# A change to a kernel

A Trainium2 kernel in raw Bass. Each change is traced through the code before it is run; then its result is given, and at the end why.

## The inputs

From the reference program:

~~~python
D_MODEL = 1024
BATCH = 1
SEQ = 256
DEPTH = 1
NSA_HEADS = 8
NSA_KV_GROUPS = 2
NSA_HPG = NSA_HEADS // NSA_KV_GROUPS
NSA_HEAD_DIM = 64
CMP_LEN = 32
CMP_STRIDE = 16
CMP_HIDDEN = 256
SEL_BLOCK = 64
SEL_TOP_N = 16
N_LOCAL_SEL = 2
WINDOW = 512
Q_BLOCK = 128
RET_HEADS = 4
RET_QK_DIM = 128
RET_V_DIM = 256
RET_CHUNK = 128
ROPE_BASE = 10000.0
REL_BUCKETS = 32
REL_MAX_DIST = 128
N_GROUPS = 4
EXPERTS_PER_GROUP = 8
N_EXPERTS = N_GROUPS * EXPERTS_PER_GROUP
EXPERT_TOP_K = 2
EXPERT_FF = 256
EPS = 1e-6
NSA_Q_W = NSA_HEADS * NSA_HEAD_DIM
NSA_KV_W = NSA_KV_GROUPS * NSA_HEAD_DIM
RET_QK_W = RET_HEADS * RET_QK_DIM
RET_V_W = RET_HEADS * RET_V_DIM
SPLITS = (NSA_Q_W, 6 * NSA_KV_W, 3 * NSA_HEADS, RET_QK_W, RET_QK_W, RET_V_W, RET_V_W, D_MODEL, D_MODEL)
IN_PROJ_W = NSA_Q_W + 6 * NSA_KV_W + 3 * NSA_HEADS + 2 * RET_QK_W + 2 * RET_V_W + 2 * D_MODEL
kernel_name = 'hybrid_nsa_retention_hmoe_block'
_drawn_inputs = setup_inputs
def setup_inputs(seed: int = 0) -> dict:
    key = jax.random.key(seed)
    ks = jax.random.split(key, 24)
    f32 = jnp.float32
    def nrm(k, shape, scale):
        return jax.random.normal(k, shape, f32) * scale
    D = D_MODEL
    return {
        'x': nrm(ks[0], (BATCH, SEQ, D), 1.0),
        'rel_bias': nrm(ks[1], (REL_BUCKETS, NSA_HEADS), 0.5),
        'norm_mix': 1.0 + nrm(ks[2], (DEPTH, D), 0.01),
        'w_in': nrm(ks[3], (DEPTH, D, IN_PROJ_W), D ** -0.5),
        'cmp_pos_k': nrm(ks[4], (DEPTH, CMP_LEN, NSA_HEAD_DIM), 0.1),
        'cmp_k_w1': nrm(ks[5], (DEPTH, CMP_LEN * NSA_HEAD_DIM, CMP_HIDDEN), (CMP_LEN * NSA_HEAD_DIM) ** -0.5),
        'cmp_k_w2': nrm(ks[6], (DEPTH, CMP_HIDDEN, NSA_HEAD_DIM), CMP_HIDDEN ** -0.5),
        'cmp_pos_v': nrm(ks[7], (DEPTH, CMP_LEN, NSA_HEAD_DIM), 0.1),
        'cmp_v_w1': nrm(ks[8], (DEPTH, CMP_LEN * NSA_HEAD_DIM, CMP_HIDDEN), (CMP_LEN * NSA_HEAD_DIM) ** -0.5),
        'cmp_v_w2': nrm(ks[9], (DEPTH, CMP_HIDDEN, NSA_HEAD_DIM), CMP_HIDDEN ** -0.5),
        'ret_norm': 1.0 + nrm(ks[10], (DEPTH, RET_V_W), 0.01),
        'w_nsa_up': nrm(ks[11], (DEPTH, NSA_Q_W, D), NSA_Q_W ** -0.5),
        'w_ret_up': nrm(ks[12], (DEPTH, RET_V_W, D), RET_V_W ** -0.5),
        'w_out': nrm(ks[13], (DEPTH, D, D), D ** -0.5),
        'norm_ffn': 1.0 + nrm(ks[14], (DEPTH, D), 0.01),
        'w_router_group': nrm(ks[15], (DEPTH, D, N_GROUPS), D ** -0.5),
        'b_router_group': nrm(ks[16], (DEPTH, N_GROUPS), 0.01),
        'w_router_expert': nrm(ks[17], (DEPTH, D, N_EXPERTS), D ** -0.5),
        'b_router_expert': nrm(ks[18], (DEPTH, N_EXPERTS), 0.01),
        'moe_w_gate': nrm(ks[19], (DEPTH, N_EXPERTS, D, EXPERT_FF), D ** -0.5),
        'moe_w_up': nrm(ks[20], (DEPTH, N_EXPERTS, D, EXPERT_FF), D ** -0.5),
        'moe_w_down': nrm(ks[21], (DEPTH, N_EXPERTS, EXPERT_FF, D), EXPERT_FF ** -0.5),
        'norm_final': 1.0 + nrm(ks[22], (D,), 0.01),
    }
def setup_inputs(seed=0):
    import zlib
    import numpy as np
    out = dict(_drawn_inputs(seed))
    spreads = {}
    factors = {'norm_mix': 3.205,
     'cmp_pos_k': 23.311,
     'ret_norm': 37.26,
     'b_router_group': 40.152,
     'b_router_expert': 32.336,
     'norm_final': 180.055,
     'cmp_pos_v': 63.527,
     'norm_ffn': 8.0}
    for name, (base, spread) in spreads.items():
        noise = np.random.default_rng([zlib.crc32(name.encode()), seed]).standard_normal(out[name].shape)
        drawn = base * np.exp(spread * noise) if base else spread * noise
        out[name] = jnp.asarray(drawn.astype(out[name].dtype))
    for name, factor in factors.items():
        out[name] = (out[name] * factor).astype(out[name].dtype)
    return out
~~~

## The kernel

This version passes the check below. Parts that the changes do not touch are left out, as marked.

~~~python
from contextlib import ExitStack
import numpy as np
import concourse.bass as bass
from concourse import mybir
F32 = mybir.dt.float32
U32 = mybir.dt.uint32
ALU = mybir.AluOpType
ACT = mybir.ActivationFunctionType
AX = mybir.AxisListType.X
P = 128
D, S = 1024, 256
KT = D // P
TT = S // P
HEADS, GROUPS, HD = 8, 2, 64
PAIRS = HEADS // 2
CMP_LEN, CMP_STRIDE, CMP_HID = 32, 16, 256
NCMP = (S - CMP_LEN) // CMP_STRIDE + 1
NC16 = 16
BUCKETS, MAX_DIST = 32, 128
RH, RQ, RV = 4, 128, 256
NG, EPG, NE, FF = 4, 8, 32, 256
# ... lines 22 to 28 stand in the diff
NEG = -1e30
COLS = dict(q=0, kv=512, ga=1280, qr=1304, kr=1816, vr=2328, gr=3352, gate_a=4376, gate_r=5400)
SLOT = KT * 512
NSLOT = 4
PARTS0 = 4
# ... lines 34 to 40 left out
def shape_tables():
# ... lines 42 to 47 left out
    ident = np.eye(P, dtype=np.float32)
    pos = np.arange(S, dtype=np.float32)
    half = RQ // 2
    inv = (np.float32(10000.0) ** (-np.arange(half, dtype=np.float32) / np.float32(half))).astype(np.float32)
    ang = (pos[:, None] * inv[None, :]).astype(np.float32)
# ... lines 53 to 63 left out
    io = np.broadcast_to(np.arange(NE, dtype=np.float32), (P, NE))
    tri = (np.arange(P)[:, None] < np.arange(P)[None, :]).astype(np.float32)
    fold = np.tile(np.eye(C, dtype=np.float32), (P // C, 1))
    packed = np.concatenate([ident, ident[::-1], mc, hm, io, rot, dec, tri, fold], 1)
# ... lines 68 to 71 left out
C_IO = C_HM + HEADS
C_ROT = C_IO + NE
# ... lines 74 to 76 left out
C_END = C_FOLD + C
BLOCKS = ["kv0", "kv1", "q", "qr", "kr", "w1k", "vr0", "w1v", "vr1", "gr0", "gr1",
          "ga0", "ga1", "gb0", "gb1", "upn", "upr0", "upr1", "out0"]
JOBS = (["vecT"] + [f"xT{i}" for i in range(4)]
# ... lines 81 to 88 left out
END_JOBS = [("out0", 4), ("out1", 5), ("out2", 6), ("x2T00", 0), ("x2T01", 1), ("out3", 7), ("x2T10", 2), ("route0", 3),
            ("x2T11", 0), ("route1", 1), ("pos", 2)]
BATCH_C = ["GU0.c", "GU1.c", "T0.c", "GU2.c", "T1.c", "GU3.c", "T2.c", "T3.c", "WT.c", "G0.n", "G1.n"]
SEG = dict(first=["G0.n", "G1.n"],
           body=BATCH_C + ["O0.c", "O1.c"],
           last=BATCH_C + ["GU0.n", "GU1.n", "T0.n", "T1.n", "O0.c", "O1.c", "GU2.n", "GU3.n", "T2.n", "T3.n",
                           "WT.n", "O0.n", "O1.n"])
SEG_BANK0 = dict(first=BATCH_C.index("G0.n") % 4, body=0, last=0)
SEG_N = {s: [sum((i + SEG_BANK0[s]) % 4 == b for i in range(len(js))) for b in range(4)] for s, js in SEG.items()}
ROUND_N = [SEG_N["first"][b] + (NB - 2) * SEG_N["body"][b] + SEG_N["last"][b] for b in range(4)]
NBANK = 8
PLACE = {j: (i % NBANK, i // NBANK) for i, j in enumerate(JOBS)}
LAST_N = [len(range(b, len(JOBS), NBANK)) for b in range(NBANK)]
for _job, _b in END_JOBS:
    PLACE[_job] = (_b, LAST_N[_b])
# ... lines 104 to 107 left out
def build(nc, a, out):
    with ExitStack() as ctx:
        def sb(name, shape, dt=F32):
            return ctx.enter_context(nc.sbuf_tensor(name, shape, dt))
        def sem(name):
            return ctx.enter_context(nc.semaphore(name))
        bank = [ctx.enter_context(nc.psum_tensor(f"bank{i}", [P, 512], F32)) for i in range(NBANK)]
        full = [sem(f"full{i}") for i in range(NBANK)]
        emptied = [sem(f"emptied{i}") for i in range(NBANK)]
        def ps(job):
            return bank[PLACE[job][0]]
        def is_full(job):
            b, n = PLACE[job]
            return full[b], n + 1
        def is_emptied(job):
            b, n = PLACE[job]
            return emptied[b], n + 1
        ring = sb("ring", [P, NSLOT * SLOT])
        x = sb("x", [P, TT, D])
        xs = sb("xs", [P, TT, D])
        def region(name, n=2048):
            return sb(name, [P, n])
        pair_a = region("hT_and_y", 4096)
        pair_b = region("vr_and_gr", 4096)
        r_kpad, r_qkT, r_X = region("keys"), region("qkT"), region("windows")
        hT = pair_a[:, 0:2048].rearrange("p (k t) -> p k t", k=KT)
        y = pair_a[:, 2048:4096].rearrange("p (t d) -> p t d", t=TT)
        vr = pair_b[:, 0:2048].rearrange("p (t d) -> p t d", t=TT)
        gr = pair_b[:, 2048:4096].rearrange("p (t d) -> p t d", t=TT)
        cst = sb("cst", [P, C_END])
        buckets = sb("buckets", [BUCKETS + 1, S + P])
        relb = sb("relb", [BUCKETS + 1, HEADS])
        vecs = sb("vecs", [NVEC, P])
# ... lines 141 to 153 stand in the diff
        hid = sb("hid", [P, 128])
        hid2 = sb("hid2", [P, 128])
        hidv = sb("hidv", [P, 2, P])
        Kc = sb("Kc", [P, GROUPS, 2, NC16])
        Vc = sb("Vc", [P, HEADS, HD])
# ... lines 159 to 166 left out
        wr = sb("wr", [P, KT, NG + NE])
        rbias = sb("rbias", [P, NG + NE])
        comb = sb("comb", [P, TT, NE])
        comb1 = sb("member", [P, TT, NE])
        ones = sb("ones", [P, P])
        posm = sb("posm", [P, TT, NE])
        zeros = sb("zeros", [P, P])
        nround = sb("nround", [P, 16])
        nround_i = sb("nround_i", [P, 1], mybir.dt.int32)
# ... lines 176 to 182 stand in the diff
        flip = cst[:, C_J:C_J + P]
        maskc = cst[:, C_MC:C_MC + TT * NC16].rearrange("p (t c) -> p t c", t=TT)
        headmask = cst[:, C_HM:C_HM + HEADS]
        tri = cst[:, C_TRI:C_TRI + P]
        fold = cst[:, C_FOLD:C_FOLD + C]
        iota = cst[:, C_IO:C_IO + NE]
        rot = cst[:, C_ROT:C_ROT + TT * 2 * RQ].rearrange("p (t s d) -> p t s d", t=TT, s=2)
        decay = cst[:, C_DEC:C_DEC + RH * S].rearrange("p (h i) -> p h i", h=RH)
        Tt = Tb[:, :].rearrange("p (h j) -> p h j", h=HEADS)
        yrT = Tb[:, :].rearrange("p (k t) -> p k t", k=KT)
        Kp = Kpad[:, :].rearrange("p (g s n) -> p g s n", g=GROUPS, s=2)
        STs = Kpad[:, 0:RH * 384].rearrange("p (h n) -> p h n", h=RH)
        prob = nsa[:, 0:3072].rearrange("p (h b n) -> p h b n", h=4, b=2)
        PT = nsa[:, 3072:6144].rearrange("p (h b n) -> p h b n", h=4, b=2)
        gate = nsa[:, 0:2 * KT * S].rearrange("p (w k t) -> p w k t", w=2, k=KT)
        m0 = nsa[:, 0:4096]
        selG = m0[:, 0:256].rearrange("p (t e s) -> p t e s", t=TT, e=BE)
        selW = m0[:, 256:512].rearrange("p (t e s) -> p t e s", t=TT, e=BE)
        selWT = m0[:, 512:768]
        hg = m0[:, 768:1792].rearrange("p (k s) -> p k s", k=KT)
        gu_sb = m0[:, 1792:2816].rearrange("p (b n) -> p b n", b=2)
# ... lines 204 to 210 stand in the diff
            ("transposers_loaded", "cst_loaded", "bias_row_of_ones", "vecs_loaded", "tables_loaded", "small_loaded", "router_loaded", "nf_loaded"))
        s_x = [sem(f"x_loaded{t}") for t in range(TT)]
        s_plg = sem("pool_gelu_chain")
        s_slot = [sem(f"slot_loaded{i}") for i in range(NSLOT)]
        s_U = [sem(f"bias_rows_loaded{h}") for h in range(HEADS)]
        s_brow, s_out = sem("bias_rows_stored"), sem("out_stored")
        s_ms, s_pl = sem("memsets_done"), sem("pool_chain")
        s_dv = sem("vector_chain")
        s_ac = sem("scalar_chain")
        s_xs = sem("xs_ready")
        s_rs, s_rstd = sem("variance_ready"), sem("rstd_ready")
        s_neg, s_exp, s_prob = sem("negmax_ready"), sem("exp_done"), sem("prob_ready")
        s_garg, s_th, s_hid = sem("gelu_arg"), sem("gelu_tanh"), sem("hidden_ready")
        s_Xb = sem("cmp_blocks_ready")
        s_cm, s_ce, s_pc = sem("cmp_max"), sem("cmp_exp"), sem("cmp_prob_ready")
        s_sg, s_sgv = sem("branch_gates_tanh"), sem("branch_gates_ready")
        s_rot = sem("rotary_done")
        s_gt, s_G = sem("swish_tanh"), sem("swish_ready")
        s_y = sem("ret_y_ready")
        s_mrg = sem("merged_ready")
        s_rm, s_re, s_comb = sem("router_args"), sem("router_exps"), sem("combine_ready")
# ... lines 232 to 238 stand in the diff
        s_nffn, s_h2, s_nr = sem("ffn_norm_loaded"), sem("expert_input_ready"), sem("rounds_ready")
        s_sel, s_tanh, s_added = sem("selection_ready"), sem("expert_tanh"), sem("batch_added")
        s_selg, s_shift = sem("selection_chain"), sem("slots_shifted")
        s_hch = sem("expert_vector_chain")
        s_M, s_seed, s_sum, s_fsq = sem("membership_ready"), sem("sums_seeded"), sem("sums_complete"), sem("final_squares")
        s_fin, s_fq, s_flast = sem("final_ready"), sem("last_quarter_scaled"), sem("last_quarter_ready")
# ... lines 245 to 254 left out
        def cols(block, n):
            return slot(block)[:, 0:KT * n].rearrange("p (k n) -> p k n", k=KT)
# ... lines 257 to 267 left out
        SRC["upn"] = (a["w_nsa_up"][0].rearrange("(k p) n -> p k n", p=P), None)
        for i in range(2):
            SRC[f"upr{i}"] = (a["w_ret_up"][0].rearrange("(k p) n -> p k n", p=P)[:, 4 * i:4 * i + 4, :], None)
            SRC[f"out{i}"] = (a["w_out"][0].rearrange("(k p) n -> p k n", p=P)[:, 4 * i:4 * i + 4, :], None)
        slots = [ring[:, i * SLOT:(i + 1) * SLOT] for i in range(NSLOT)]
# ... lines 273 to 279 stand in the diff
            base = LAST_N[k] + i // 4
            if seg != "first":
                base += SEG_N["first"][k]
            if seg == "last":
                base += (NB - 2) * SEG_N["body"][k]
# ... lines 285 to 288 left out
        def step_out(*at):
            k, n = place(*at)
            return emptied[k], n + 1
        def rounds(eng, body):
            body(0)
            eng.wait_ge(s_nr, 1)
            left = eng.value_load(nround_i[0:1, 0:1], min_val=1, max_val=ROUNDS)
            with eng.If(left > 1):
                with eng.Fori(1, ROUNDS) as r:
# ... lines 298 to 301 left out
        def _(sp):
            for t in range(TT):
                sp.dma_start(x[:, t, :], a["x"][0, t * P:(t + 1) * P, :]).then_inc(s_x[t], 16)
            sp.dma_start(cst[:, 0:C_MC], a["packed"][:, 0:C_MC]).then_inc(s_cst, 16)
            def load(bi):
                b = BLOCKS[bi]
                if bi >= NSLOT:
                    sp.wait_ge(*is_full(LAST_USE[BLOCKS[bi - NSLOT]]))
                src, n = SRC[b]
                dst = cols(b, n) if n else slot(b).rearrange("p (k n) -> p k n", k=src.shape[1])
                sp.dma_start(dst, src).then_inc(loaded(b)[0], 16)
            for i in range(PARTS0):
                ks = slice(i * KT // PARTS0, (i + 1) * KT // PARTS0)
                sp.dma_start(cols("kv0", 512)[:, ks, :], SRC["kv0"][0][:, ks, :]).then_inc(s_slot[0], 16)
            load(1)
            sp.dma_start(cst[:, C_MC:C_END], a["packed"][:, C_MC:C_END]).then_inc(s_cst2, 16)
            load(2)
            load(3)
            sp.wait_ge(*is_emptied("btab"))
            sp.dma_start(bdram, etab[:, :]).then_inc(s_brow, 16)
            sp.wait_ge(s_brow, 16)
            for h in range(HEADS):
                src = bass.AP(bdram.tensor, h * 384, [[1, P], [1, S]])
                sp.dma_start(U[:, h * S:(h + 1) * S], src).then_inc(s_U[h], 16)
            gate_v = a["moe_w_gate"][0].rearrange("e (k p) f -> e p k f", p=P)
            up_v = a["moe_w_up"][0].rearrange("e (k p) f -> e p k f", p=P)
            down_v = a["moe_w_down"][0].rearrange("e (k p) n -> e p k n", p=P)
            def expert(v, j, e):
                return v[j:NE - BE + j + 1][bass.ds(e, 1)].rearrange("e p k n -> (e p) k n")
            def load_gu(j, e):
                for w, v in enumerate((gate_v, up_v)):
                    sp.dma_start(GU[j][:, :, w, :], expert(v, j, e)).then_inc(s_gu[j], 16)
            def load_dw(js, e):
                for h in range(2):
                    for j in js:
                        cs = slice(h * 512, (h + 1) * 512)
                        sp.dma_start(DW[j][:, :, cs], expert(down_v[:, :, :, cs], j, e)).then_inc(s_dw[j][h], 16)
            for bi in range(4, BLOCKS.index("upr1") + 1):
                load(bi)
            load_dw((0, 1), 0)
            sp.wait_ge(*is_full("Y11"))
            load_dw((2, 3), 0)
            load(BLOCKS.index("out0"))
            sp.wait_ge(s_y, TT)
            sp.dma_start(slot("out1").rearrange("p (k n) -> p k n", k=4), SRC["out1"][0]).then_inc(s_out1, 16)
            def vec(dst, src, s):
                sp.dma_start(dst, src.rearrange("(a n) -> a n", a=1).broadcast_to((P, D))).then_inc(s, 16)
            sp.wait_ge(*is_full("yrT3"))
            load_gu(0, 0)
            sp.wait_ge(*is_full("up7"))
# ... lines 352 to 369 stand in the diff
                    for j in range(BE):
                        load_gu(j, 0)
                    load_dw(range(BE), 0)
                with sp.Fori(0, NB - 2) as b:
                    for j in range(BE):
                        sp.wait_ge(*step_full("body", f"GU{j}.c", r, b))
                        load_gu(j, b * BE + BE)
                    sp.wait_ge(*step_full("body", "O1.c", r, b))
                    load_dw(range(BE), b * BE + BE)
                for j in range(NRES, BE):
# ... lines 380 to 387 stand in the diff
                        sp.wait_ge(s_fin, 2 * t + n + 1)
                    else:
                        sp.wait_ge(s_flast, 1)
                    sp.dma_start(out[0, t * P:(t + 1) * P, n * 512:(n + 1) * 512], xs[:, t, n * 512:(n + 1) * 512]).then_inc(s_out, 16)
            sp.wait_ge(s_out, 64)
        @block.gpsimd
        def _(pool):
# ... lines 395 to 406 left out
            pool.memset(rt[:, :, :], -3e38)
# ... lines 408 to 413 left out
            pool.dma_start(wr[:, :, NG:NG + NE], a["w_router_expert"][0].rearrange("(k p) g -> p k g", p=P)).then_inc(s_rw, 16)
            pool.dma_start(rbias[:, 0:NG], a["b_router_group"].broadcast_to((P, NG))).then_inc(s_rw, 16)
            pool.dma_start(rbias[:, NG:NG + NE], a["b_router_expert"].broadcast_to((P, NE))).then_inc(s_rw, 16)
            pool.wait_ge(*is_emptied("kvcT"))
            pool.wait_ge(*is_emptied("vecT"))
            for i in range(2):
                for g in range(GROUPS):
                    win = X[:, i, g, :].rearrange("p (c u two) -> p u c two", u=8, two=2)
                    for hi in range(2):
                        ins = pool.tensor_tensor(Xb[:, i, 8 * hi:8 * hi + 8, g, 0:NCMP], win[:, :, hi:hi + NCMP, 0],
                                                 vecT[:, 24 + 16 * i + 8 * hi:32 + 16 * i + 8 * hi].unsqueeze(2).broadcast_to((P, 8, NCMP)), ALU.add)
            ins.then_inc(s_Xb, 1)
            k = [0]
            def link(ins):
                k[0] += 1
                ins.then_inc(s_plg, 1)
                pool.wait_ge(s_plg, k[0])
# ... lines 431 to 433 left out
            link(pool.tensor_scalar(hid2[:, :], hid2[:, :], 0.044715, 1.0, ALU.mult, ALU.add))
            pool.tensor_tensor(hid2[:, :], hid2[:, :], hid[:, :], ALU.mult).then_inc(s_garg, 1)
            pool.wait_ge(s_th, 1)
            link(pool.tensor_scalar(hid2[:, :], hid2[:, :], 1.0, 1.0, ALU.mult, ALU.add))
# ... lines 438 to 450 left out
            for t in range(TT):
                pool.wait_ge(s_xn, t + 1)
                pool.tensor_tensor(xs[:, t, :], xs[:, t, :], nffn, ALU.mult).then_inc(s_xr, 1)
# ... lines 454 to 456 left out
            pool.wait_ge(s_nf, 16)
            pool.wait_ge(s_fq, 1)
            pool.tensor_tensor(xs[:, 1, 512:D], xs[:, 1, 512:D], nf[:, 512:D], ALU.mult).then_inc(s_flast, 1)
        @block.tensor
        def _(pe):
            def begin(job):
                b, n = PLACE[job]
                if n > 0:
                    pe.wait_ge(emptied[b], n)
                return bank[b]
            def done(job, ins):
                ins.then_inc(full[PLACE[job][0]], 1)
# ... lines 469 to 473 left out
            def features(job, block, c0s, n=512):
                o = begin(job)
                pe.wait_ge(*loaded(block))
                for i, c0 in enumerate(c0s):
                    for k in range(KT):
                        ins = mm(o[:, i * S:(i + 1) * S], cols(block, n)[:, k, c0:c0 + P], hT[:, k, :], k == 0, k == KT - 1)
                done(job, ins)
            def tokens(job, block, ts, c0, w, n=512):
                o = begin(job)
                pe.wait_ge(*loaded(block))
                for i, t in enumerate(ts):
                    for k in range(KT):
                        ins = mm(o[:, i * w:(i + 1) * w], hT[:, k, t * P:(t + 1) * P], cols(block, n)[:, k, c0:c0 + w],
                                 k == 0, k == KT - 1)
                done(job, ins)
            def transposes(job, srcs):
                o = begin(job)
                for i, s in enumerate(srcs):
                    ins = nc.tensor.transpose(o[:, i * P:(i + 1) * P], s, ident)
# ... lines 493 to 497 left out
            def scores(t, h):
# ... lines 499 to 501 left out
                for b in range(2):
                    ins = mm(o[:, b * S:b * S + w], qT[:, h // 2, t * P:(t + 1) * P],
# ... lines 504 to 590 left out
            for t in range(TT):
                for pr in range(PAIRS):
                    ins = mm(o[:, t * P + pr * 32:t * P + pr * 32 + 32], qT[:, pr, t * P:(t + 1) * P],
# ... lines 594 to 654 left out
            for i in range(KT):
                o = begin(f"up{i}")
                for k in range(4):
                    mm(o[:, 0:S], wn[:, k, i * P:(i + 1) * P], yaT[:, k, :], k == 0, k == 3)
                for k in range(KT):
                    w = slot(f"upr{k // 4}").rearrange("p (k n) -> p k n", k=4)
                    ins = mm(o[:, S:2 * S], w[:, k % 4, i * P:(i + 1) * P], yrT[:, k, :], k == 0, k == KT - 1)
# ... lines 662 to 664 left out
            def project(t, n):
                o = begin(f"out{2 * t + n}")
                for k in range(KT):
# ... lines 668 to 670 left out
                    ins = mm(o[:, :], gate[:, 0, k, t * P:(t + 1) * P], w[:, k % 4, n * 512:(n + 1) * 512],
                             k == 0, k == KT - 1)
# ... lines 673 to 676 left out
            def route(t):
                have(f"x2T{t}0", f"x2T{t}1")
                o = begin(f"route{t}")
                for k in range(KT):
                    ins = mm(o[:, 0:NG + NE], h2T[:, k, t * P:(t + 1) * P], wr[:, k, :], k == 0, k == KT - 1)
# ... lines 682 to 689 left out
            pe.wait_ge(s_wr, 1)
            route(0)
            stream_transposes(1, 1)
            route(1)
            for b in range(4, NBANK):
# ... lines 695 to 703 stand in the diff
            mm(o[:, NE:2 * NE], ones[:, :], comb1[:, 0, :], False, True)
# ... lines 705 to 710 stand in the diff
                    k, n = place(seg, job, r, b)
                    pe.wait_ge(emptied[k], n)
                    return bank[k]
                def end(job, ins):
                    ins.then_inc(full[place(seg, job, r, b)[0]], 1)
# ... lines 716 to 726 left out
                def weight_transposes(x, n):
                    pe.wait_ge(s_w, n + 1)
                    o = start(f"WT.{x}")
                    for t in range(TT):
                        ins = nc.tensor.transpose(o[:, t * P:(t + 1) * P], selW[:, t, :, :].rearrange("p e s -> p (e s)"), ident)
                    end(f"WT.{x}", ins)
                def gate_up(x, j):
                    gate_up_w, _, wait, _ = weights(x)[j]
                    pe.wait_ge(*wait)
                    o = start(f"GU{j}.{x}")
                    for kk in range(2):
                        for c in range(4):
                            k = 4 * kk + c
                            ins = mm(o[c * C:(c + 1) * C, :], hg[:, k, j * C:(j + 1) * C],
                                     gate_up_w[:, k, :, :].rearrange("p w f -> p (w f)"), kk == 0, kk == 1)
                    end(f"GU{j}.{x}", ins)
                def turn(x, j):
                    out(f"GU{j}.{x}")
                    o = start(f"T{j}.{x}")
                    for q in range(4):
                        ins = mm(o[:, q * C:(q + 1) * C], gu_sb[:, j % 2, q * P:(q + 1) * P], fold, True, True)
                    end(f"T{j}.{x}", ins)
                def down(x, buf):
                    for j in range(BE):
                        out(f"T{j}.{x}")
                    for h in range(2):
                        for j in range(BE):
                            pe.wait_ge(*weights(x)[j][3][h])
                        o = start(f"O{h}.{x}")
                        for f in range(2):
                            for j in range(BE):
                                ins = mm(o[j * C:(j + 1) * C, :], hide[:, buf, j, f, :],
                                         weights(x)[j][1][:, f, h * 512:(h + 1) * 512], f == 0, f == 1)
                        end(f"O{h}.{x}", ins)
                def combine(x):
                    out(f"WT.{x}")
                    for h in range(2):
                        out(f"O{h}.{x}")
                        for t in range(TT):
                            ins = add(2 * t + h, selWT[:, t * P:(t + 1) * P], o_sb[:, h, :], False, False)
                    ins.then_inc(s_added, 1)
                n = r * NB + b if seg != "last" else r * NB + (NB - 2)
# ... lines 769 to 771 left out
                for h in range(2):
                    pe.wait_ge(*step_out("body", f"G{h}.n", r, (b if seg == "body" else NB - 2) - 1))
# ... lines 774 to 783 left out
                if seg == "last":
# ... lines 785 to 793 left out
                    return
                gate_up("n", 2)
                gate_up("n", 3)
                turn("n", 2)
                turn("n", 3)
# ... lines 799 to 815 stand in the diff
            ins.then_inc(s_sum, 1)
        @block.scalar
        def _(act):
            def take(job):
                act.wait_ge(*is_full(job))
                return ps(job)
            def freed(job, ins):
                ins.then_inc(emptied[PLACE[job][0]], 1)
# ... lines 824 to 853 left out
            for i in range(2):
                o = take(f"qT{i}")
                copy(f"qT{i}", qT[:, 2 * i:2 * i + 2, :], o[:, :].rearrange("p (a t) -> p a t", a=2), HD ** -0.5)
            for i in range(4):
                o = take(f"U{i}")
                copy(f"U{i}", Tb[:, i * 512:(i + 1) * 512], o[:, :])
# ... lines 860 to 867 left out
            def probs_out(h):
                for b in range(2):
                    o = take(f"PT{h}.{b}")
                    if h >= 4:
                        act.wait_ge(*is_full(f"PV{(h - 4) // 2}"))
# ... lines 873 to 913 left out
            for pr in range(2):
                o = take(f"PV{pr}")
                copy(f"PV{pr}", yaT[:, pr, :], o[:, 0:S])
# ... lines 917 to 925 left out
            copy("PV2", yaT[:, 2, :], o[:, 0:S])
# ... lines 927 to 933 left out
            act.wait_ge(*is_full("PV3"))
            merge_gate(0, 0)
            o = take("PV3")
            copy("PV3", yaT[:, 3, :], o[:, 0:S])
# ... lines 938 to 945 left out
            def normed(t):
                act.wait_ge(s_rstd, 6 + t)
                nc.scalar.activation(xs[:, t, :], x[:, t, :], ACT.Copy, scale=st[:, 36 + t:37 + t]).then_inc(s_xn, 1)
# ... lines 949 to 959 left out
            for t in range(TT):
                nc.scalar.activation(rt[:, t, 110:114], rt[:, t, 0:4], ACT.Exp, bias=rt[:, t, 108:109],
                                     accum_out=rt[:, t, 109:110]).then_inc(s_re, 1)
            act.wait_ge(s_rm, 2)
            nc.scalar.activation(rt[:, :, 106:107], rt[:, :, 106:107], ACT.Exp).then_inc(s_re, 1)
            def steps(seg, r, b):
                def out_of(job, dst, src=slice(0, 512)):
                    k, _ = place(seg, job, r, b)
                    act.wait_ge(*step_full(seg, job, r, b))
                    nc.scalar.activation(dst, bank[k][:, src], ACT.Copy).then_inc(emptied[k], 1)
                def gathered():
                    out_of("G0.n", hg[:, 0:4, :].rearrange("p k s -> p (k s)"))
                def tanh(x, j, buf=0):
                    job = f"T{j}.{x}"
                    act.wait_ge(*step_full(seg, job, r, b))
                    nc.scalar.activation(th_sb[:, buf, j, :, :].rearrange("p f s -> p (f s)"), bank[place(seg, job, r, b)[0]][:, 0:2 * C],
                                         ACT.Tanh, scale=0.5).then_inc(s_tanh, 1)
                if seg == "first":
                    gathered()
                    return
                out_of("GU1.c", gu_sb[:, 1, :])
                tanh("c", 0)
                tanh("c", 1)
                out_of("GU3.c", gu_sb[:, 1, :])
                tanh("c", 2)
                tanh("c", 3)
                out_of("WT.c", selWT[:, :], slice(0, S))
                gathered()
                if seg == "last":
                    out_of("GU1.n", gu_sb[:, 1, :])
                    tanh("n", 0, 1)
                    tanh("n", 1, 1)
                out_of("O0.c", o_sb[:, 0, :])
                if seg == "last":
                    out_of("GU3.n", gu_sb[:, 1, :])
                    tanh("n", 2, 1)
                    tanh("n", 3, 1)
                    out_of("WT.n", selWT[:, :], slice(0, S))
                    out_of("O0.n", o_sb[:, 0, :])
# ... lines 999 to 1002 left out
                steps("last", r, 0)
# ... lines 1004 to 1009 left out
            nc.scalar.activation(xs[:, 1, 512:D], bank[7][:, :], ACT.Copy, scale=st[:, 39:40]).then_inc(s_fq, 1)
        @block.vector
        def _(dve):
            chain = [0]
            def link(ins):
                chain[0] += 1
                ins.then_inc(s_dv, 1)
                dve.wait_ge(s_dv, chain[0])
            V = nc.vector
            def take(job):
                dve.wait_ge(*is_full(job))
                return ps(job)
            def freed(job, ins):
                ins.then_inc(emptied[PLACE[job][0]], 1)
            def tsc(o, i, s1, s2, op0, op1):
                return V.tensor_scalar(o, i, s1, s2, op0, op1)
            def rms_scale(col, n_rstd, n_x):
# ... lines 1027 to 1032 left out
                tsc(st[:, col:col + 2], st[:, 200:202], 1.0 / D, EPS, ALU.mult, ALU.add).then_inc(s_rs, 1)
# ... lines 1034 to 1042 left out
            for t in range(TT):
                tsc(xs[:, t, :], x[:, t, :], st[:, 32 + t:33 + t], None, ALU.mult, ALU.bypass).then_inc(s_xs, 1)
# ... lines 1045 to 1061 left out
            dve.wait_ge(*is_full("xT3"))
# ... lines 1063 to 1072 left out
            def biased(h):
# ... lines 1074 to 1076 left out
                if h >= 4:
                    dve.wait_ge(*is_full(f"PT{h - 4}.1"))
# ... lines 1079 to 1089 left out
                tsc(mneg[:, :, h, :], mx[:, :, h, :], -1.0, None, ALU.mult, ALU.bypass).then_inc(s_neg, 1)
# ... lines 1091 to 1124 left out
            for t in range(TT):
                j0 = (TT - 1 - t) * P + CMP_LEN - 1
                n = min(NCMP, (S - 1 - j0) // CMP_STRIDE + 1)
                ins = V.tensor_tensor(Pc[:, t, :, 0:n], o[:, t * P:(t + 1) * P].rearrange("p (h c) -> p h c", c=NC16)[:, :, 0:n],
                                      Tt[:, :, j0:j0 + (n - 1) * CMP_STRIDE + 1:CMP_STRIDE], ALU.add)
            freed("Sc", ins)
            dve.wait_ge(*is_emptied("Sc"))
            link(V.tensor_reduce(m16, p3, AX, ALU.max))
# ... lines 1133 to 1138 left out
            link(V.tensor_reduce(s16, p3, AX, ALU.add))
            link(tsc(s16, s16, 1e-30, None, ALU.max, ALU.bypass))
            link(V.reciprocal(s16, s16))
# ... lines 1142 to 1146 left out
            def swish(t, n):
# ... lines 1148 to 1151 left out
                freed(f"gr{n}{t}", V.scalar_tensor_tensor(g, g, 1.0, o[:, :], ALU.add, ALU.mult))
# ... lines 1153 to 1164 left out
            for i, (t, hp) in enumerate(((0, 0), (0, 1), (1, 0), (1, 1))):
# ... lines 1166 to 1172 left out
                tsc(st[:, 8 + 4 * i:10 + 4 * i], st[:, 120:124].rearrange("p (a b) -> p b a", b=2)[:, 1, :], EPS, None,
                    ALU.add, ALU.bypass).then_inc(s_rs, 1)
                dve.wait_ge(s_rstd, 2 + i)
                if i == 0:
                    for q in range(4):
                        dve.wait_ge(*is_full(f"U{q}"))
                for j in range(2):
                    ins = tsc(y[:, t, (2 * hp + j) * RV:(2 * hp + j + 1) * RV], o[:, j * RV:(j + 1) * RV],
# ... lines 1181 to 1189 left out
            for i in range(4):
                o = take(f"yrT{i}")
                for j in range(2):
                    k = 2 * i + j
                    ins = tsc(yrT[:, k, :], o[:, j * S:(j + 1) * S], vecT[:, 16 + k:17 + k], 0.5, ALU.mult, ALU.mult)
                freed(f"yrT{i}", ins)
            for i in range(KT):
# ... lines 1197 to 1200 left out
                V.scalar_tensor_tensor(gate[:, 0, i, :], gate[:, 0, i, :], 1.0, o[:, 0:S], ALU.add, ALU.mult)
                freed(f"up{i}", V.scalar_tensor_tensor(gate[:, 1, i, :], gate[:, 1, i, :], 1.0, o[:, S:2 * S], ALU.add, ALU.mult))
                dve.wait_ge(*is_emptied(f"up{i}"))
                V.tensor_tensor(gate[:, 0, i, :], gate[:, 0, i, :], gate[:, 1, i, :], ALU.add).then_inc(s_mrg, 1)
            dve.wait_ge(s_rw, 64)
            V.tensor_tensor(wr[:, :, :], wr[:, :, :], vecT[:, KT:2 * KT].unsqueeze(2).broadcast_to((P, KT, NG + NE)), ALU.mult).then_inc(s_wr, 1)
            def residual(t, n):
                o = take(f"out{2 * t + n}")
                xx = x[:, t, n * 512:(n + 1) * 512]
                freed(f"out{2 * t + n}", V.scalar_tensor_tensor(xx, o[:, :], 0.5, xx, ALU.mult, ALU.add))
            def variance(t):
                dve.wait_ge(s_sq, 2 * t + 2)
                link(V.tensor_tensor(st[:, 200 + t:201 + t], st[:, 204 + 2 * t:205 + 2 * t], st[:, 205 + 2 * t:206 + 2 * t], ALU.add))
                tsc(st[:, 4 + t:5 + t], st[:, 200 + t:201 + t], 1.0 / D, EPS, ALU.mult, ALU.add).then_inc(s_rs, 1)
            def stream_out(t, n):
                o = take(f"x2T{t}{n}")
                freed(f"x2T{t}{n}", V.tensor_copy(h2T[:, 4 * n:4 * n + 4, t * P:(t + 1) * P], o[:, :].rearrange("p (k t) -> p k t", k=4)))
# ... lines 1218 to 1227 left out
            for t in range(TT):
                o = take(f"route{t}")
                freed(f"route{t}", V.scalar_tensor_tensor(rt[:, t, 0:36], o[:, 0:36], st[:, 36 + t:37 + t], rbias[:, :], ALU.mult, ALU.add))
            for t in range(TT):
                dve.wait_ge(*is_emptied(f"route{t}"))
            link(V.tensor_copy(rt[:, :, 40:44], rt[:, :, 0:4]))
            for t in range(TT):
                ins = V.max(rt[:, t, 48:56], rt[:, t, 40:48])
            link(ins)
            tsc(rt[:, :, 108:109], rt[:, :, 48:49], -1.0, None, ALU.mult, ALU.bypass).then_inc(s_rm, 1)
            for t in range(TT):
                ins = V.max_index(ri[:, t, 0:8], rt[:, t, 48:56], rt[:, t, 40:48])
            link(ins)
            link(V.tensor_copy(rt[:, :, 104:105], ri[:, :, 0:1]))
            for t in range(TT):
                ins = tsc(rt[:, t, 56:60], iota[:, 0:4], rt[:, t, 104:105], None, ALU.is_equal, ALU.bypass)
            link(ins)
            V.tensor_scalar(rt[:, :, 60:64], rt[:, :, 56:60], -1.0, 1e30, ALU.add, ALU.mult)
            for t in range(TT):
                ins = V.tensor_tensor(rt[:, t, 64:96].rearrange("p (g e) -> p g e", g=NG),
                                      rt[:, t, 4:36].rearrange("p (g e) -> p g e", g=NG),
                                      rt[:, t, 56:60].unsqueeze(2).broadcast_to((P, NG, EPG)), ALU.mult)
            link(ins)
            for t in range(TT):
                ins = V.tensor_tensor(rt[:, t, 64:96].rearrange("p (g e) -> p g e", g=NG),
                                      rt[:, t, 64:96].rearrange("p (g e) -> p g e", g=NG),
                                      rt[:, t, 60:64].unsqueeze(2).broadcast_to((P, NG, EPG)), ALU.add)
            link(ins)
            for t in range(TT):
                ins = V.max(rt[:, t, 96:104], rt[:, t, 64:96])
            link(ins)
            V.tensor_tensor(rt[:, :, 106:107], rt[:, :, 97:98], rt[:, :, 96:97], ALU.subtract).then_inc(s_rm, 1)
            for t in range(TT):
                ins = V.max_index(ri[:, t, 8:16], rt[:, t, 96:104], rt[:, t, 64:96])
            link(ins)
            link(V.tensor_copy(rt[:, :, 104:106], ri[:, :, 8:10]))
            for t in range(TT):
                tsc(comb1[:, t, :], iota, rt[:, t, 104:105], None, ALU.is_equal, ALU.bypass)
# ... lines 1266 to 1292 stand in the diff
                    k, _ = place(seg, job, r, b if seg == "body" else 0)
                    dve.wait_ge(*step_full(seg, job, r, b if seg == "body" else 0))
                    V.tensor_copy(dst, bank[k][:, src]).then_inc(emptied[k], 1)
                def gathered():
                    out_of("G1.n", hg[:, 4:8, :].rearrange("p k s -> p (k s)"))
                def hidden(x, j):
                    m, buf = (n, 0) if x == "c" else (n + 1, 1)
                    dve.wait_ge(s_tanh, m * BE + j + 1)
                    k, _ = place(seg, f"T{j}.{x}", r, 0)
                    h, t = (v[:, buf, j, :, :].rearrange("p f s -> p (f s)") for v in (hide, th_sb))
                    V.scalar_tensor_tensor(h, t, 1.0, bank[k][:, 0:2 * C], ALU.add, ALU.mult).then_inc(s_hch, 1)
                    dve.wait_ge(s_hch, m * BE + j + 1)
                    V.tensor_tensor(h, h, bank[k][:, 2 * C:4 * C], ALU.mult).then_inc(emptied[k], 1)
                def batch_cols(v, t, c):
                    return v[:, t, bass.ds(c * BE, BE)].unsqueeze(2).broadcast_to((P, BE, C))
                def select(c):
                    for t in range(TT):
                        V.tensor_tensor(selG[:, t, :, :], iota[:, 0:C].unsqueeze(1).broadcast_to((P, BE, C)),
                                        batch_cols(posm, t, c), ALU.is_equal).then_inc(s_sel, 1)
                def select_weights(m, c):
                    dve.wait_ge(s_sel, m * TT + TT)
                    for t in range(TT):
                        ins = V.tensor_tensor(selW[:, t, :, :], selG[:, t, :, :], batch_cols(comb, t, c), ALU.mult)
                    ins.then_inc(s_w, 1)
                if seg == "first":
                    if not isinstance(r, int):
# ... lines 1319 to 1324 stand in the diff
                out_of("GU0.c", gu_sb[:, 0, :])
                hidden("c", 0)
                select(b + 1)
                out_of("GU2.c", gu_sb[:, 0, :])
# ... lines 1329 to 1334 left out
                if seg == "last":
# ... lines 1336 to 1339 left out
                if seg == "last":
# ... lines 1341 to 1344 left out
            def one_round(r):
                steps("first", r, 0)
                with dve.Fori(0, NB - 2) as b:
                    steps("body", r, b)
                steps("last", r, NB - 2)
# ... lines 1350 to 1352 left out
            link(V.tensor_tensor_reduce(m0[:, 2560:3072], m0[:, 2048:2560], m0[:, 2048:2560], 1.0, 0.0, ALU.mult, ALU.add, st[:, 213:214]))
            for t in range(TT):
                dve.wait_ge(s_fsq, 2 + t)
                link(V.tensor_tensor(st[:, 202 + t:203 + t], st[:, 210 + 2 * t:211 + 2 * t], st[:, 211 + 2 * t:212 + 2 * t], ALU.add))
                tsc(st[:, 6 + t:7 + t], st[:, 202 + t:203 + t], 1.0 / D, EPS, ALU.mult, ALU.add).then_inc(s_rs, 1)
            dve.wait_ge(s_nf, 16)
            for q in range(3):
                t, w = q // 2, slice((q % 2) * 512, (q % 2 + 1) * 512)
                dve.wait_ge(s_rstd, 8 + t)
                V.scalar_tensor_tensor(xs[:, t, w], bank[4 + q][:, :], st[:, 38 + t:39 + t], nf[:, w], ALU.mult, ALU.mult).then_inc(s_fin, 1)
_INS = ["x", "rel_bias", "norm_mix", "w_in", "cmp_pos_k", "cmp_k_w1", "cmp_k_w2", "cmp_pos_v", "cmp_v_w1", "cmp_v_w2",
        "ret_norm", "w_nsa_up", "w_ret_up", "w_out", "norm_ffn", "w_router_group", "b_router_group",
        "w_router_expert", "b_router_expert", "moe_w_gate", "moe_w_up", "moe_w_down", "norm_final"]
def kernel(**inputs):
# ... lines 1367 to 1375 left out
    out = nc.dram_tensor("out_0", (1, S, D), F32, kind="ExternalOutput").ap()
# ... lines 1377 to 1379 left out
~~~

## The check

Each version is built for the chip and then run in the instruction-level simulator with its race detector on. The run must end, and the outputs must be finite and agree with the reference within bounds. A version can fail by a data race, a semaphore race, a deadlock, NaN or inf, wrong values, a read of memory that it has not written, or a refusal by the build. The simulator fills memory that was never written with NaN and refuses most reads of bytes that still belong to an earlier tile.

## Change 1, to the kernel above

~~~diff
--- before.py
+++ after.py
@@ -22,7 +22,7 @@
 EPS = 1e-6
 C = 32
 BE = P // C
-NRES = 2
+NRES, NRES_DOWN = 2, 3
 NB = NE // BE
 ROUNDS = S // C
 NVEC = 3 * KT + CMP_LEN
@@ -141,13 +141,14 @@
         vecT = sb("vecT_sb", [P, NVEC])
         etab = sb("etab", [HEADS, 384])
         Tb = sb("Tb", [P, HEADS * S])
-        qT = sb("qT", [P, PAIRS, S])
+        q_and_ya = region("queries_and_attention")
+        qT = q_and_ya[:, 0:1024].rearrange("p (a t) -> p a t", a=PAIRS)
+        yaT = q_and_ya[:, 1024:2048].rearrange("p (a t) -> p a t", a=PAIRS)
         Kpad = r_kpad
         vsel = sb("vsel", [P, TT, P])
         vwin = sb("vwin", [P, TT, P + 24])
         nsa = sb("nsa", [P, 6144])
         qkT = r_qkT[:, :].rearrange("p (s h t) -> p s h t", s=2, h=RH)
-        yaT = sb("yaT", [P, PAIRS, S])
         X = r_X[:, 0:1024].rearrange("p (v g t) -> p v g t", v=2, g=GROUPS)
         Xb = r_X[:, 1024:2048].rearrange("p (v l g c) -> p v l g c", v=2, l=CMP_LEN // 2, g=GROUPS)
         w2 = sb("w2", [P, 2, 2, HD])
@@ -176,7 +177,7 @@
         rt = sb("rt", [P, TT, 160])
         ri = sb("ri", [P, TT, 16], U32)
         nffn = yaT[:, :, :].rearrange("p a t -> p (a t)")
-        nf = qT[:, :, :].rearrange("p a t -> p (a t)")
+        nf = r_X[:, 0:D]
         rtmp = yaT[:, 0:2, :].rearrange("p a t -> p (a t)")
         bdram = nc.dram_tensor("bias_rows", (HEADS, 384), F32, kind="Internal").ap()
         ident = cst[:, C_ID:C_ID + P]
@@ -204,7 +205,7 @@
         o_sb = m0[:, 2816:3840].rearrange("p (h n) -> p h n", h=2)
         m1 = cst[:, C_DEC:C_DEC + 1024].rearrange("p (a b j f s) -> p a b j f s", a=2, b=2, j=BE, f=2)
         hide, th_sb = m1[:, 0], m1[:, 1]
-        h2T = Tb[:, :].rearrange("p (k t) -> p k t", k=KT)
+        h2T = nsa[:, 2048:4096].rearrange("p (k t) -> p k t", k=KT)
         U = y[:, :, :].rearrange("p t d -> p (t d)")
         qkr = xs[:, :, :].rearrange("p t (s d) -> p t s d", s=2)
         s_cst, s_cst2, s_relone, s_vec, s_tab, s_small, s_rw, s_nf = (sem(n) for n in
@@ -232,7 +233,7 @@
         s_gu = [sem(f"gate_up_loaded{j}") for j in range(BE)]
         s_dw = [[sem(f"down_half{h}_loaded{j}") for h in range(2)] for j in range(BE)]
         s_gu_res = [sem(f"resident_gate_up_loaded{j}") for j in range(NRES)]
-        s_dw_res = [sem(f"resident_down_loaded{j}") for j in range(NRES)]
+        s_dw_res = [sem(f"resident_down_loaded{j}") for j in range(NRES_DOWN)]
         s_out1 = sem("out1_loaded")
         s_sq, s_xn, s_xr, s_w = sem("squares_summed"), sem("x_normed"), sem("expert_input_done"), sem("selection_weights_ready")
         s_wr = sem("router_weights_scaled")
@@ -273,7 +274,8 @@
         GU = [b.rearrange("p (k w f) -> p k w f", k=KT, w=2) for b in (pair_a[:, :], slots[0], slots[1], slots[3])]
         DW = [b.rearrange("p (k n) -> p k n", k=2) for b in (r_X[:, :], r_qkT[:, :], nsa[:, 4096:6144], r_kpad[:, :])]
         GU_res = [b.rearrange("p (k w f) -> p k w f", k=KT, w=2) for b in (slots[2], pair_b[:, :])]
-        DW_res = [b.rearrange("p (k n) -> p k n", k=2) for b in (Tb[:, :], x[:, :, :].rearrange("p t d -> p (t d)"))]
+        DW_res = [b.rearrange("p (k n) -> p k n", k=2)
+                  for b in (Tb[:, :], x[:, :, :].rearrange("p t d -> p (t d)"), q_and_ya[:, :])]
         def place(seg, job, r, b=0):
             i = SEG[seg].index(job)
             k = (i + SEG_BANK0[seg]) % 4
@@ -352,18 +354,18 @@
             vec(nffn, a["norm_ffn"][0], s_nffn)
             for j in range(1, BE):
                 load_gu(j, 0)
-            vec(nf, a["norm_final"], s_nf)
+            def load_dw_res(j):
+                sp.dma_start(DW_res[j], down_v[NE - BE + j]).then_inc(s_dw_res[j], 16)
+            load_dw_res(0)
             sp.wait_ge(*is_full("out3"))
             for j in range(NRES):
-                e = NE - BE + j
                 for w, v in enumerate((gate_v, up_v)):
-                    sp.dma_start(GU_res[j][:, :, w, :], v[e]).then_inc(s_gu_res[j], 16)
-                if j == 0:
-                    sp.wait_ge(*is_full("route1"))
-                else:
-                    sp.wait_ge(s_seed, 1)
-                    sp.wait_ge(s_xn, TT)
-                sp.dma_start(DW_res[j], down_v[e]).then_inc(s_dw_res[j], 16)
+                    sp.dma_start(GU_res[j][:, :, w, :], v[NE - BE + j]).then_inc(s_gu_res[j], 16)
+            sp.wait_ge(s_seed, 1)
+            sp.wait_ge(s_xn, TT)
+            load_dw_res(1)
+            sp.wait_ge(s_xr, TT)
+            load_dw_res(2)
             def one_round(r):
                 if not isinstance(r, int):
                     sp.wait_ge(*step_full("last", "O1.n", r - 1))
@@ -380,8 +382,9 @@
                     sp.wait_ge(*step_full("last", f"GU{j}.c", r))
                     load_gu(j, (NB - 1) * BE)
                 sp.wait_ge(*step_full("last", "O1.c", r))
-                load_dw(range(NRES, BE), (NB - 1) * BE)
+                load_dw(range(NRES_DOWN, BE), (NB - 1) * BE)
             rounds(sp, one_round)
+            vec(nf, a["norm_final"], s_nf)
             for t in range(TT):
                 for n in range(2):
                     if 2 * t + n < 3:
@@ -695,9 +698,10 @@
                 pe.wait_ge(emptied[b], LAST_N[b])
             def add(q, l, r, s, e, w=512):
                 return nc.tensor.matmul(bank[4 + q][:, 0:w], l, r, start=s, stop=e, skip_group_check=True)
-            for q in range(4):
-                ins = add(q, ident, x[:, q // 2, (q % 2) * 512:(q % 2 + 1) * 512], True, False)
-            ins.then_inc(s_seed, 1)
+            def seed(q):
+                return add(q, ident, x[:, q // 2, (q % 2) * 512:(q % 2 + 1) * 512], True, False)
+            for q in range(3):
+                seed(q)
             o = begin("pos")
             pe.wait_ge(s_M, 1)
             mm(o[:, 0:2 * NE], tri, comb1[:, :, :].rearrange("p t e -> p (t e)"), True, False)
@@ -705,6 +709,7 @@
             for t in range(TT):
                 ins = mm(o[:, 2 * NE:3 * NE], ones[:, :], comb1[:, t, :], t == 0, t == 1)
             done("pos", ins)
+            seed(3).then_inc(s_seed, 1)
             pe.wait_ge(s_xr, TT)
             def steps(seg, r, b, weights):
                 def start(job):
@@ -799,17 +804,22 @@
                 weight_transposes("n", n + 1)
                 down("n", 1)
                 combine("n")
-            def streamed(j, m):
-                return GU[j], DW[j], (s_gu[j], m * 32 + 32), [(s_dw[j][h], m * 16 + 16) for h in range(2)]
-            resident = [(GU_res[j], DW_res[j], (s_gu_res[j], 32), [(s_dw_res[j], 16)] * 2) for j in range(NRES)]
+            def streamed(j, m, m_down=None):
+                m_down = m if m_down is None else m_down
+                return GU[j], DW[j], (s_gu[j], m * 32 + 32), [(s_dw[j][h], m_down * 16 + 16) for h in range(2)]
+            def last_batch(r):
+                ws = [streamed(j, r * NB + (NB - 1)) for j in range(BE)]
+                for j in range(NRES_DOWN):
+                    gu = (GU_res[j], (s_gu_res[j], 32)) if j < NRES else (ws[j][0], ws[j][2])
+                    ws[j] = (gu[0], DW_res[j], gu[1], [(s_dw_res[j], 16)] * 2)
+                return ws
             def one_round(r):
                 def current(b):
-                    return [streamed(j, r * (NB - (j < NRES)) + b) for j in range(BE)]
+                    return [streamed(j, r * (NB - (j < NRES)) + b, r * (NB - (j < NRES_DOWN)) + b) for j in range(BE)]
                 steps("first", r, 0, None)
                 with pe.Fori(0, NB - 2) as b:
                     steps("body", r, b, lambda x: current(b))
-                steps("last", r, 0, lambda x: current(NB - 2) if x == "c" else
-                      resident + [streamed(j, r * NB + (NB - 1)) for j in range(NRES, BE)])
+                steps("last", r, 0, lambda x: current(NB - 2) if x == "c" else last_batch(r))
             rounds(pe, one_round)
             for q in range(4):
                 ins = add(q, zeros[:, :], zeros[:, 0:1], False, True, 1)
@@ -1266,27 +1276,29 @@
                 ins = tsc(rt[:, t, 124:156], iota, rt[:, t, 105:106], None, ALU.is_equal, ALU.bypass)
             link(ins)
             V.tensor_tensor(comb1[:, :, :], comb1[:, :, :], rt[:, :, 124:156], ALU.add).then_inc(s_M, 1)
-            dve.wait_ge(s_re, 3)
-            link(tsc(rt[:, :, 107:108], rt[:, :, 106:107], 1.0, None, ALU.add, ALU.bypass))
-            link(V.tensor_tensor(rt[:, :, 107:108], rt[:, :, 107:108], rt[:, :, 109:110], ALU.mult))
-            link(V.reciprocal(rt[:, :, 107:108], rt[:, :, 107:108]))
-            link(tsc(rt[:, :, 120:121], rt[:, :, 107:108], 0.5, None, ALU.mult, ALU.bypass))
-            link(V.tensor_tensor(rt[:, :, 121:122], rt[:, :, 120:121], rt[:, :, 106:107], ALU.mult))
-            for t in range(TT):
-                ins = tsc(comb[:, t, :], iota, rt[:, t, 104:105], rt[:, t, 120:121], ALU.is_equal, ALU.mult)
-                ins = tsc(rt[:, t, 124:156], iota, rt[:, t, 105:106], rt[:, t, 121:122], ALU.is_equal, ALU.mult)
-            link(ins)
-            link(V.tensor_tensor(comb[:, :, :], comb[:, :, :], rt[:, :, 124:156], ALU.add))
+            dve.wait_ge(s_M, 1)
+            link(tsc(posm[:, :, :], comb1[:, :, :], -1.0, 1e9, ALU.add, ALU.mult))
             o = take("pos")
             V.tensor_reduce(nround[:, 0:1], o[:, 2 * NE:3 * NE], AX, ALU.max)
-            link(tsc(posm[:, :, :], comb1[:, :, :], -1.0, 1e9, ALU.add, ALU.mult))
-            V.scalar_tensor_tensor(posm[:, :, :], o[:, 0:2 * NE].rearrange("p (t e) -> p t e", t=TT), 0.0,
-                                   posm[:, :, :], ALU.add, ALU.add).then_inc(emptied[PLACE["pos"][0]], 1)
-            link(tsc(nround[:, 8:16], iota[:, 0:ROUNDS], -float(C), nround[:, 0:1], ALU.mult, ALU.add))
-            link(tsc(nround[:, 8:16], nround[:, 8:16], 0.0, None, ALU.is_gt, ALU.bypass))
-            link(V.tensor_reduce(nround[:, 1:2], nround[:, 8:16], AX, ALU.add))
-            V.tensor_copy(nround_i[:, :], nround[:, 1:2]).then_inc(s_nr, 1)
+            V.tensor_tensor(posm[:, :, :], o[:, 0:2 * NE].rearrange("p (t e) -> p t e", t=TT),
+                            posm[:, :, :], ALU.add).then_inc(emptied[PLACE["pos"][0]], 1)
             dve.wait_ge(*is_emptied("pos"))
+            def routing_weights():
+                link(tsc(nround[:, 8:16], iota[:, 0:ROUNDS], -float(C), nround[:, 0:1], ALU.mult, ALU.add))
+                link(tsc(nround[:, 8:16], nround[:, 8:16], 0.0, None, ALU.is_gt, ALU.bypass))
+                link(V.tensor_reduce(nround[:, 1:2], nround[:, 8:16], AX, ALU.add))
+                V.tensor_copy(nround_i[:, :], nround[:, 1:2]).then_inc(s_nr, 1)
+                dve.wait_ge(s_re, 3)
+                link(tsc(rt[:, :, 107:108], rt[:, :, 106:107], 1.0, None, ALU.add, ALU.bypass))
+                link(V.tensor_tensor(rt[:, :, 107:108], rt[:, :, 107:108], rt[:, :, 109:110], ALU.mult))
+                link(V.reciprocal(rt[:, :, 107:108], rt[:, :, 107:108]))
+                link(tsc(rt[:, :, 120:121], rt[:, :, 107:108], 0.5, None, ALU.mult, ALU.bypass))
+                link(V.tensor_tensor(rt[:, :, 121:122], rt[:, :, 120:121], rt[:, :, 106:107], ALU.mult))
+                for t in range(TT):
+                    ins = tsc(comb[:, t, :], iota, rt[:, t, 104:105], rt[:, t, 120:121], ALU.is_equal, ALU.mult)
+                    ins = tsc(rt[:, t, 124:156], iota, rt[:, t, 105:106], rt[:, t, 121:122], ALU.is_equal, ALU.mult)
+                link(ins)
+                link(V.tensor_tensor(comb[:, :, :], comb[:, :, :], rt[:, :, 124:156], ALU.add))
             def steps(seg, r, b):
                 n = r * NB + b
                 def out_of(job, dst, src=slice(0, 512)):
@@ -1319,6 +1331,8 @@
                         V.tensor_scalar(posm[:, :, :], posm[:, :, :], -float(C), None, ALU.add, ALU.bypass).then_inc(s_shift, 1)
                         dve.wait_ge(s_shift, r)
                     select(0)
+                    if isinstance(r, int):
+                        routing_weights()
                     select_weights(n, 0)
                     gathered()
                     return
~~~

### Trace

1. Hunks in order.
   - `NRES_DOWN = 3`.
   - `qT` and `yaT` become halves of a 2048-column region `queries_and_attention`.
   - `nf` moves from `qT` to `r_X[:, 0:D]`.
   - `h2T` moves from `Tb` to `nsa[:, 2048:4096]`.
   - `s_dw_res` gets three semaphores, and `DW_res` gains `q_and_ya` as its third buffer.
   - SP: the `nf` load goes to the end, and the resident loads are reordered.
   - SP: the last-batch down reload covers only j = 3.
   - PE: seed 3 and `s_seed` come after `pos`.
   - PE: `streamed`, `last_batch` and `current` use separate down counts.
   - DVE: `posm` comes first, and the weights and `nround` chain become `routing_weights()`, called after `select(0)`.

2. Space and views. Two tensors of 1024 floats become one of 2048, so SBUF does not grow. `qT[:, 2 * i:2 * i + 2, :]` and `yaT[:, pr, :]` index the same [P, 4, 256] shape. `region` is defined above its new use. One more semaphore is allocated; the printed lists show fewer than the 256 on the core, of which some are reserved.

3. `h2T` on `nsa[2048:4096]`. `gate` is `nsa[0:4096]` as [w, k, t], so this is exactly `gate[:, 1]`. Its last printed reader is DVE's `V.tensor_tensor(gate[:, 0, i, :], gate[:, 0, i, :], gate[:, 1, i, :], ALU.add)`. `stream_out`, also on DVE, writes `h2T` later in its FIFO, after waiting on x2T jobs.
   - Does `project` still need these bytes? It reads `gate[:, 0, k, ...]`, columns 0 to 2047, so it does not.
   - What later overwrites `h2T`? In the rounds, `gu_sb` (1792:2816) and `o_sb` (2816:3840) do. Both are written after `GU*.c` or `O*.c` is full, and PE issues those after `route(1)`. Matmuls complete in program order by the Trainium skill's TensorE page, so the route reads are over.
   - `hg` ends at 1792, and `selWT` at 768. `DW[2]` starts at 4096.
   - The scratch destination of ScalarE's `s_sq` squares is in left-out lines; nothing printed puts it in this range.

4. `Tb` as `DW_res[0]`, now loaded earlier. `load_dw_res(0)` follows `sp.wait_ge(*is_full("up7"))`. The `up` jobs are the readers of `yrT`, and up7 is the last of them, so every PE read is complete. DVE's `Tt` reads and `yrT` writes precede the `yrT` data that PE consumed. With `h2T` gone from `Tb`, no printed later access remains other than the expert matmuls, which wait on `s_dw_res[0]` >= 16.

5. `q_and_ya` as `DW_res[2]`. The lower half, `qT`, is last read by score matmuls, long before `up7`. The upper half is `yaT`, then `nffn`, which is read by Pool in `pool.tensor_tensor(xs[:, t, :], xs[:, t, :], nffn, ALU.mult).then_inc(s_xr, 1)`. SP waits `s_xr` >= 2, both increments, before the load, which also follows the `nffn` DMA because Pool consumed it. `rtmp` shares these bytes, but the `nffn` DMA already overwrites it after `up7`. The old `nf` in `qT` would have clashed, and it has moved.

6. `nf` on `r_X`, which is `DW[0]`: can the load land under a live weight? SP issues it after `rounds`. In the final round SP last waited for `step_full("last", "O1.c", r)`. In segment `last`, batch NB-2 = 6 is `c`, so O0.c and O1.c are the last readers of `DW[0]`. Batch 7 uses `DW_res[0..2]` and `DW[3]`.
   - Is a DMA into `DW[0]` still in flight? Batch 0 is loaded at the start, and the body loads `b * BE + BE` for b = 0 to 5, that is batches 1 to 6. PE waited for both halves of batch 6 before O1.c, so none is.
   - A further round would reload `DW[0]`, but SP reaches the `nf` load only when its rounds are over.
   - Consumers: Pool and DVE both wait `s_nf` >= 16, DVE after its rounds. No wait needed inside the rounds depends on `s_nf`.

7. Down counts. Streamed down loads per round are 7 for j = 0, 1, 2 and 8 for j = 3. `r * (NB - (j < NRES_DOWN)) + b` gives these.
   - For j = 2, r = 0, b = 6 the wait is 6*16+16 = 112, which is seven loads. For r = 1, b = 0 it is 7*16+16 = 128, the eighth load. This matches.
   - Gate/up for j = 2 stays at 8 per round. In `last_batch`, `ws[2]` takes `ws[j][0], ws[j][2]` at m = 7, so the wait is 7*32+32 = 256, eight pairs of 16. This matches.
   - j = 3 down at m = 7 gives 128, eight loads.
   - Resident down is one DMA of 16 for both halves, and `[(s_dw_res[j], 16)] * 2` waits for it. Expert numbers NE-BE+j = 28, 29, 30 are batch 7's. SP reloads `range(3, 4)` for batch 7.

8. PE reorder. `seed(0..2)` write banks 4 to 6; `pos` uses bank 2; `seed(3)` writes bank 7. The emptied waits for banks 4 to 7 stand ahead of all of them. Each seed has start True in its own bank and `pos` touches none of them, so no written-bit is lost before `combine` adds. `s_seed` rides on the last seed, and in-order completion makes it cover all four. SP then overwrites `x` only after `s_seed` and `s_xn` = 2. `pos` needs `s_M`, which comes from DVE and depends on no load behind SP's `s_seed` wait, so no cycle arises.

9. DVE front. `comb1` is completed with `s_M`, and `dve.wait_ge(s_M, 1)` orders the `posm` read after it. `link` orders `posm` before the add. The new `V.tensor_tensor(posm, o, posm, ALU.add)` has one PSUM input and one SBUF input, which the Trainium skill's PSUM page allows. It equals the old (o + 0) + posm. The reduce ahead of it reads the same bank on the same FIFO engine, so the emptied increment follows both. `wait_ge(*is_emptied("pos"))` then guards `posm` for `select(0)`, and `nround[:, 0:1]`, written by the earlier instruction, for the chain.
   - `select(0)` writes `nsa[0:256]`, which is old `gate[:, 0, 0]`. DVE has taken all `out` jobs by then, so PE's reads are over.

10. `routing_weights`. It runs only when `isinstance(r, int)`, in `body(0)`, so the static `chain` counts are used once and stay in order; the final links continue from them. `s_nr` is raised inside `body(0)`, and every engine that calls `rounds` waits for it after its own `body(0)`.
    - Could round 0 of another engine need `s_nr` first? The printed `rounds` places the wait after the body, so it does not.
    - `wait_ge(s_re, 3)` depends on ScalarE exps fed by `s_rm`, both already raised. `comb` is linked before `select_weights(n, 0)` reads it. The scratch columns of `rt` at 104:106 and 124:156 have been read by `comb1` before their reuse, with `dve.wait_ge(s_M, 1)` in between. No deadlock or stale read appears.

11. Weighing. Every moved buffer has an ordering wait and every count matches its producer. The riskiest new access is the `nf` DMA over `DW[0]`. `sp.wait_ge(*step_full("last", "O1.c", r))`, together with batch 7 using resident down weights, closes it. What remains is the unseen scratch of left-out lines in `nsa[2048:4096]`. The forecast is that the version passes.

Verdict before the run: it passes the check (chance of passing: 88 in 100).

### Result

The version passed the check.

## Why change 1 passed

A near version failed with a data race:

~~~text
RaceCondition: Single-core race (core 0)
READ(member) without proper synchronization with prior op WRITE(member) which is DVE instruction #284, but this READ is only synchronized with DVE instructions through #283.
Prior Instruction I-3362 : DVE TensorTensor wait:S[vector_chain]>=49 out=[dt.float32@member_set:[[64, 128], [1, 64]]] in=[dt.float32@member_set:[[64, 128], [1, 64]], dt.float32@rt_set+124:[[320, 128], [160, 2], [1, 32]]] op=AluOpType.add  update:S[membership_ready]++1
[cut]
~~~

From that version to this one:

~~~diff
--- before.py
+++ after.py
@@ -384,6 +384,6 @@
                 sp.wait_ge(*step_full("last", "O1.c", r))
                 load_dw(range(NRES_DOWN, BE), (NB - 1) * BE)
-                vec(nf, a["norm_final"], s_nf)
             rounds(sp, one_round)
+            vec(nf, a["norm_final"], s_nf)
             for t in range(TT):
                 for n in range(2):
@@ -1277,4 +1277,5 @@
             link(ins)
             V.tensor_tensor(comb1[:, :, :], comb1[:, :, :], rt[:, :, 124:156], ALU.add).then_inc(s_M, 1)
+            dve.wait_ge(s_M, 1)
             link(tsc(posm[:, :, :], comb1[:, :, :], -1.0, 1e9, ALU.add, ALU.mult))
             o = take("pos")
~~~

The easiest place to break was the hoisted `posm` line. It now directly follows the instruction that completes `comb1`, on the same engine. That write raises `s_M`, not the `link` semaphore, so no earlier `link` covers it. `dve.wait_ge(s_M, 1)` is the line that orders the read after the write.

The near version lacked this wait. It also loaded `nf` inside `one_round`, which the printed part of the message does not concern. Its message names the pair's writer: the DVE add into `member` that updates `membership_ready`, #284, while the READ is synchronized only through #283. The cut message does not print the reader. In the printed code the DVE read of `comb1` directly after that write is `link(tsc(posm[:, :, :], comb1[:, :, :], ...))`, PE's printed reads follow `pe.wait_ge(s_M, 1)`, and the repair puts the new wait directly before the `posm` line.

Before the change the same read stood after `take("pos")`, whose matmul follows PE's `pe.wait_ge(s_M, 1)`, and after several linked DVE instructions. The hoist removed both protections, and the new wait replaces them.

The message reports a READ that is not synchronized with the DVE write before it. That being on the same engine does not excuse the wait is stated by the Trainium skill's VectorE page: the DRAIN does not make such a read safe.

Several other moved accesses have printed orders or matching counts: `is_full("up7")` before `Tb` is loaded, `s_xr` before `q_and_ya`, and down counts of 7 loads per round for j = 0 to 2.

On a chip. No chip run of this version is shown, and a pass in the simulator leaves that open.

The trace in hindsight. Step 9 decided it: "`dve.wait_ge(s_M, 1)` orders the `posm` read after it" names the very wait whose absence fails the near version. Recounted and right: 112 and 128 for the j = 2 down waits, 256 for gate/up, bank 2 for `pos`, and `gate[:, 1]` as columns 2048 to 4095. Step 11 ranked the `nf` load as riskiest, while the near run's first report is the `member` read.

Steps 3 and 5 rest partly on left-out lines: the `s_sq` scratch destination, the `qT` readers and Pool's wait on `s_nffn`. Step 10's "every engine" also rests partly on unprinted `rounds` calls. The pass settles those doubts for the simulator run only.

To carry over. When a DVE read is hoisted to stand directly after the DVE write it depends on, check that a wait that covers this write (such as one on the semaphore that it raises) or an explicit drain lies between them, since the waits formerly in between no longer cover it.
